# A change to a kernel

A Trainium2 kernel in raw Bass. Each change is traced through the code before it is run; then its result is given, and at the end why.

## The inputs

From the reference program:

~~~python
D_MODEL = 1024
BATCH = 1
SEQ = 256
DEPTH = 2
GRID_W = 64
CTX_LEN = 256
EPS = 1e-6
HEAD_DIM = 64
ATT_HEADS = D_MODEL // 128
ATT_KV_HEADS = ATT_HEADS // 4
ATT_GROUP = ATT_HEADS // ATT_KV_HEADS
WINDOW = 128
BLOCK = 128
ROPE_THETA = 10000.0
ATT_W = ATT_HEADS * HEAD_DIM
KV_W = ATT_KV_HEADS * HEAD_DIM
GLA_HEADS = D_MODEL // 256
GLA_DK = 64
GLA_DV = 64
GLA_LOWRANK = 16
GLA_TAU = 16.0
GLA_CHUNK = 64
GLA_KW = GLA_HEADS * GLA_DK
GLA_VW = GLA_HEADS * GLA_DV
CONV_CH = D_MODEL // 4
CONV_K = 3
MIX_W = ATT_W + GLA_VW + CONV_CH
IN_SIZES = (ATT_W, KV_W, KV_W, GLA_KW, GLA_KW, GLA_VW, GLA_VW, GLA_VW, GLA_LOWRANK, GLA_LOWRANK, CONV_CH, CONV_CH, CONV_CH)
IN_W = ATT_W + 2 * KV_W + 2 * GLA_KW + 3 * GLA_VW + 2 * GLA_LOWRANK + 3 * CONV_CH
D_FF = ((8 * D_MODEL // 3 + 127) // 128) * 128
N_EXPERTS = 8
TOP_K = 2
D_FF_EXPERT = D_FF // 2
N_DENSE = (DEPTH + 1) // 2
N_MOE = DEPTH // 2
kernel_name = 'hybrid_parallel_heads_dit_block'
F32 = jnp.float32
def setup_inputs(seed: int = 0) -> dict:
    key = jax.random.key(seed)
    ks = jax.random.split(key, 24)
    D = D_MODEL
    nrm = lambda k, shape, s: jax.random.normal(k, shape, F32) * s
    return {
        'x': nrm(ks[0], (BATCH, SEQ, D), 1.0),
        'c': nrm(ks[1], (BATCH, D), 1.0),
        'ctx': nrm(ks[2], (BATCH, CTX_LEN, D), 1.0),
        'c_ctx': nrm(ks[3], (D,), 1.0),
        'w_mod': nrm(ks[4], (DEPTH, D, 6 * D), 0.5 * D ** -0.5),
        'b_mod': nrm(ks[5], (DEPTH, 6 * D), 0.02),
        'norm1_g': 1.0 + nrm(ks[6], (DEPTH, D), 0.05),
        'norm2_g': 1.0 + nrm(ks[7], (DEPTH, D), 0.05),
        'w_in': nrm(ks[8], (DEPTH, D, IN_W), D ** -0.5),
        'w_out': nrm(ks[9], (DEPTH, MIX_W, D), MIX_W ** -0.5),
        'attn_sink': nrm(ks[10], (DEPTH, ATT_HEADS), 0.5),
        'gla_w2_f': nrm(ks[11], (DEPTH, GLA_LOWRANK, GLA_KW), GLA_LOWRANK ** -0.5),
        'gla_b_f': nrm(ks[12], (DEPTH, GLA_KW), 0.5),
        'gla_w2_b': nrm(ks[13], (DEPTH, GLA_LOWRANK, GLA_KW), GLA_LOWRANK ** -0.5),
        'gla_b_b': nrm(ks[14], (DEPTH, GLA_KW), 0.5),
        'gla_norm_g': 1.0 + nrm(ks[15], (DEPTH, GLA_DV), 0.05),
        'conv_w': nrm(ks[16], (DEPTH, CONV_K, CONV_CH), CONV_K ** -0.5),
        'ffn_w_gu': nrm(ks[17], (N_DENSE, D, 2 * D_FF), D ** -0.5),
        'ffn_w_down': nrm(ks[18], (N_DENSE, D_FF, D), D_FF ** -0.5),
        'router_w': nrm(ks[19], (N_MOE, D, N_EXPERTS), D ** -0.5),
        'expert_w_gu': nrm(ks[20], (N_MOE, N_EXPERTS, D, 2 * D_FF_EXPERT), D ** -0.5),
        'expert_w_down': nrm(ks[21], (N_MOE, N_EXPERTS, D_FF_EXPERT, D), D_FF_EXPERT ** -0.5),
        'final_norm_g': 1.0 + nrm(ks[22], (D,), 0.05),
    }
def setup_inputs(seed=0):
    import zlib
    import numpy as np
    out = dict(_drawn_inputs(seed))
    spreads = {}
    factors = {'attn_sink': 27.296, 'gla_norm_g': 3.801}
    for name, (base, spread) in spreads.items():
        noise = np.random.default_rng([zlib.crc32(name.encode()), seed]).standard_normal(out[name].shape)
        drawn = base * np.exp(spread * noise) if base else spread * noise
        out[name] = __import__('jax').numpy.asarray(drawn.astype(out[name].dtype))
    for name, factor in factors.items():
        out[name] = (out[name] * factor).astype(out[name].dtype)
    return out
~~~

## The kernel

This version passes the check below. Parts that the changes do not touch are left out, as marked.

~~~python
from contextlib import ExitStack
import numpy as np
import concourse.bass as bass
from concourse import mybir
F32 = mybir.dt.float32
F32R = mybir.dt.float32r
I32 = mybir.dt.int32
U32 = mybir.dt.uint32
ALU = mybir.AluOpType
ACT = mybir.ActivationFunctionType
AX = mybir.AxisListType
P = 128
D = 1024
KT = D // P
CTX, LAT = 256, 256
T = CTX + LAT
# ... lines 17 to 19 left out
HEADS, HD = 8, 64
AT = HEADS * HD // P
CH = 64
# ... lines 23 to 27 left out
NE = 8
MODT = 6 * D // P
# ... lines 30 to 37 left out
def build(nc, d, out):
    ctx = ExitStack()
    with ctx:
        def sb(name, shape, dt=F32, stack=ctx):
            return stack.enter_context(nc.sbuf_tensor(name, shape, dt))
# ... lines 43 to 45 left out
        xT = sb("xT", [P, KT, T])
        ident = sb("ident", [P, P])
# ... lines 48 to 54 left out
        iota = sb("iota", [P, NE])
# ... lines 56 to 67 left out
        router = sb("router", [P, KT, NE])
        mod = sb("mod", [P, LAYERS, 2 * MODT])
# ... lines 70 to 83 left out
        logits = sb("logits", [P, 2, NE])
        top = sb("top", [P, 2, 8])
        topi = sb("topi", [P, 2, 8], U32)
# ... lines 87 to 92 stand in the diff
        region.close()
        gtt = sb("gtt", [P, 2, GT, T])
        gqp = sb("gqp", [P, 2, GT, T])
# ... lines 96 to 98 left out
        region = ExitStack()
# ... lines 100 to 102 left out
        region.close()
        region = ExitStack()
        htm = sb("htm", [P, 2, D], F32, region)
# ... lines 106 to 128 stand in the diff
        lk = sb("lk", [P, GT, T], F32, region)
        lq = sb("lq", [P, GT, T], F32, region)
# ... lines 131 to 134 left out
        cx = sb("cx", [P, 2, 2, LAT + 2], F32, region)
# ... lines 136 to 145 left out
        region = ExitStack()
        outT = sb("outT", [P, KT, LAT], F32, region)
# ... lines 148 to 155 left out
        ps = ctx.enter_context(nc.psum_tensor("ps", [P, 8, 512], F32))
        def sem(name):
            return ctx.enter_context(nc.semaphore(name))
# ... lines 159 to 205 left out
        mixlo = sems("mixlo", LAYERS)
# ... lines 207 to 219 left out
        alo_ready = sems("alo_ready", LAYERS)
# ... lines 221 to 231 left out
        moe_const = sem("moe_const")
        sel_ready = sem("sel_ready")
        pos_done = sem("pos_done")
        passes_ready = sem("passes_ready")
        htm_done = sem("htm_done")
        htm_out = sem("htm_out")
        pair_ready = sem("pair_ready")
# ... lines 239 to 251 stand in the diff
        act_order = sem("act_order")
        dve_order = sem("dve_order")
        def pairs(n0, n1):
            return [("mod", n // (MODT // 2), n % (MODT // 2) * 2 + h) for n in range(n0, n1) for h in range(2)]
# ... lines 256 to 274 left out
        weights0 = [p for p, unit in enumerate(stream0) if unit[0] != "mod"]
# ... lines 276 to 318 left out
        def _(sp):
# ... lines 320 to 347 left out
            sp.wait_ge(passes_ready, 1)
# ... lines 349 to 400 left out
        def att_tiles(l):
            return [2, 3] if l else [2, 3, 0, 1]
# ... lines 403 to 409 left out
        def _(pe):
# ... lines 411 to 503 left out
            def gla(l):
                reads = list(gla_reads(l))
                n_u = n_at = n_o = 0
                for dr in range(2):
# ... lines 508 to 524 left out
                    for step, t in enumerate(gla_tiles(dr)):
# ... lines 526 to 529 left out
                        for c in range(2):
                            for h in range(4):
                                p, hh = h // 2, h % 2
                                mm = nc.tensor.matmul(
# ... lines 534 to 543 left out
                        for p in range(GT):
                            mm = nc.tensor.matmul(ps[:, n_at % 2, 2 * p * P:2 * (p + 1) * P],
# ... lines 546 to 564 left out
                        for ci, c in enumerate(gla_chunks(dr)):
                            for h in range(4):
                                p, hh = h // 2, h % 2
                                o0 = h * P + hh * CH
                                mm = nc.tensor.matmul(
# ... lines 570 to 573 left out
                        mm.then_inc(o_done[l], 1)
                        n_o += 1
                pe.wait_ge(o_out[l], n_o)
                for j in range(AT + 1):
                    src = aq[:, j, CTX:T] if j < AT else ak[:, CTX:T]
                    mm = nc.tensor.matmul(ps[:, j // 2, (j % 2) * LAT:(j % 2) * LAT + LAT], rot[:, :], src,
                                          start=True, stop=True)
                mm.then_inc(rot_done[l], 1)
# ... lines 582 to 585 left out
                for f in range(GT):
                    for n, t in enumerate(reads):
                        mm = nc.tensor.transpose(ps[:, 4 + f, t * P:(t + 1) * P],
                                                 gb[:, n // 2, (n % 2) * 256 + f * P:(n % 2) * 256 + (f + 1) * P],
                                                 ident[:, :])
                    mm.then_inc(yT_done[l], 1)
            def attention(l):
# ... lines 593 to 604 left out
                def turn(i):
                    if i == 1:
                        pe.wait_ge(mixlo[l], GT)
# ... lines 608 to 610 left out
                    for k in range(keys(i)):
                        mm = nc.tensor.transpose(ps[:, 3 + i % 2, k * P:(k + 1) * P],
                                                 prob[:, i % 3, k * P:(k + 1) * P], ident[:, :])
                    mm.then_inc(pT_done[l], 1)
                def pv(i):
                    n, h = i // HEADS, i % HEADS
                    pe.wait_ge(pT_out[l], i + 1)
                    if h == 0 and n >= 2:
                        pe.wait_ge(alo_ready[l], n - 1)
                    kv = CH * (h % 2)
                    for k in range(keys(i)):
                        mm = nc.tensor.matmul(ps[kv:kv + HD, 5 + n % 2, h // 2 * P:(h // 2 + 1) * P],
                                              vt[:, k, kv:kv + HD], probT[:, i % 2, k * P:(k + 1) * P],
                                              start=(k == 0), stop=(k == keys(i) - 1))
                    mm.then_inc(pv_done[l], 1)
# ... lines 626 to 636 left out
            def out_projection(l):
# ... lines 638 to 640 left out
                pe.wait_ge(mixlo[l], 4)
                pe.wait_ge(p_ready[l], HEADS * n_att)
                def attended(k):
                    if k < AT:
                        pe.wait_ge(alo_ready[l], n_att)
# ... lines 646 to 656 left out
            def ffn(l, v0, blocks):
                c0 = q_col(l)
                with pe.Fori(0, blocks) as i:
# ... lines 660 to 669 left out
                    for m in range(KT):
# ... lines 671 to 674 left out
                        if m >= 2:
                            pe.wait_ge(down_out[l], i * KT + m)
# ... lines 677 to 701 stand in the diff
                    pe.wait_ge(flo_ready[1], i * FJ + (j - 1))
# ... lines 703 to 708 stand in the diff
                with pe.Fori(0, n_pass) as i:
                    pe.wait_ge(hs_ready, i + 1)
                    for j in range(FJ):
                        for half in range(2):
# ... lines 713 to 716 left out
                            for kk in range(4):
# ... lines 718 to 720 left out
                                nc.tensor.matmul(o, hs_hi[:, k, :], wl, start=False, stop=False)
                                mm = nc.tensor.matmul(o, hs_lo[:, k, :], wh, start=False, stop=(k == KT - 1))
# ... lines 723 to 735 stand in the diff
                        s = v % H
                        for j, c, n, w in pieces[u]:
# ... lines 738 to 743 left out
                            mm = nc.tensor.matmul(o, elo[:, j, :], whi[:, s, w:w + n], start=False,
                                                  stop=(j == FJ - 1), skip_group_check=True)
                        mm.then_inc(split_used, 1)
# ... lines 747 to 756 stand in the diff
                    norm_sum(0, 2 * n - 4)
                    norm_sum(0, 2 * n - 3)
# ... lines 759 to 771 left out
            for k in range(KT):
                pe.wait_ge(hlo_done, KT * 3 + k + 1)
                for part in (hhi, hlo):
                    mm = nc.tensor.matmul(ps[0:NE, 7, 0:LAT], router[:, k, :], part[:, k, CTX:T].bitcast(F32),
                                          start=(k == 0 and part is hhi), stop=(k == KT - 1 and part is hlo))
            mm.then_inc(lgT_done, 1)
            for t in range(2):
                for k in range(KT):
                    for part in (hhi, hlo):
                        mm = nc.tensor.matmul(ps[:, 2 * t + k // 4, (k % 4) * P:(k % 4 + 1) * P],
                                              part[:, k, CTX + t * P:CTX + (t + 1) * P].bitcast(F32), ident[:, :],
                                              start=(part is hhi), stop=(part is hlo))
                mm.then_inc(htm_done, 1)
                if t == 0:
                    pe.wait_ge(lgT_out, 1)
                    for n in range(2):
                        mm = nc.tensor.transpose(ps[:, 7, n * NE:(n + 1) * NE], lgT[:, n * P:(n + 1) * P],
                                                 ident[0:NE, 0:NE])
                    mm.then_inc(lg_done, 1)
            pe.wait_ge(sel_ready, 1)
            pe.wait_ge(moe_const, 32)
# ... lines 793 to 798 left out
            pe.wait_ge(htm_out, 2)
# ... lines 800 to 803 left out
        def _(act):
            done = [0]
            def then(ins):
                done[0] += 1
                ins.then_inc(act_order, 1)
                act.wait_ge(act_order, done[0])
            act.dma_start(c_raw[:, :], d["c"]).then_inc(c_in, 16)
            act.dma_start(ident[:, :], d["ident"]).then_inc(ident_in, 16)
            act.dma_start(xT[:, :, :], d["x"]).then_inc(x_in, 16)
            def hi(v):
                split_hi(act, v, cols_of(v))
            def mod_rows(n):
                if n % 2:
# ... lines 817 to 820 left out
                    nc.scalar.activation(modrow[:, g % 2, :], ps[:, 7, :], ACT.Copy).then_inc(modrow_out, 1)
            def norm_squares(n, k):
# ... lines 823 to 826 left out
                nc.scalar.activation(sq[:, k % 2, c0:T], xT[:, k, c0:T], ACT.Square).then_inc(sq_ready, 1)
# ... lines 828 to 832 left out
            def norm_hi(n):
                c0 = first_col(n)
                for k in range(KT):
                    act.wait_ge(hf_ready, KT * n + k + 1)
                    nc.scalar.activation(hhi[:, k, c0:T], hf[:, k % 2, c0:T], ACT.Copy).then_inc(hhi_done, 1)
# ... lines 838 to 899 left out
            def gla(l):
                reads = list(gla_reads(l))
                n_o = 0
                for dr in range(2):
# ... lines 904 to 906 left out
                    for p in range(GT):
# ... lines 908 to 910 left out
                        for c in range(2):
                            rows = slice(c * CH, (c + 1) * CH)
                            ins = nc.scalar.activation(gkt[rows, :, c, p * P:(p + 1) * P],
                                                       ps[rows, 4 * dr + p, :].rearrange("p (t n) -> p t n", t=NTT),
                                                       ACT.Copy)
                        ins.then_inc(kt_out[l], 1)
# ... lines 917 to 919 left out
                    for step, t in enumerate(gla_tiles(dr)):
                        if l == 0:
                            mod_rows(PAIR_GLA + NTT * dr + step)
                        if t in reads:
                            act.wait_ge(o_done[l], n_o + 1)
                            nc.scalar.activation(
                                go[:, t, 256 * dr:256 * dr + 256].rearrange("p (g b n) -> p g b n", b=2, n=CH),
                                ps[:, 2 + n_o % 2, :].rearrange("p (g b n) -> p g b n", g=2, n=CH)[:, :, ::3, :],
                                ACT.Copy).then_inc(o_out[l], 1)
# ... lines 929 to 946 left out
            def attention(l):
# ... lines 948 to 957 left out
                for i in range(n_items + 4):
# ... lines 959 to 970 left out
                    if 2 <= i < n_items + 2:
# ... lines 972 to 975 left out
                        nc.scalar.activation(probT[:, j % 2, 0:keys(j) * P], ps[:, 3 + j % 2, 0:keys(j) * P],
                                             ACT.Copy).then_inc(pT_out[l], 1)
# ... lines 978 to 988 left out
            def ffn(l, v0, blocks):
                c0 = q_col(l)
                with act.Fori(0, blocks) as i:
                    for r in range(BLOCK):
# ... lines 993 to 999 left out
                        if r < 2 * FJ and r % 2 == 1:
                            act.wait_ge(fh_ready[l], i * FJ + (j + 1))
                            nc.scalar.activation(fhi[:, j, c0:T], hf[:, j % 2, c0:T], ACT.Copy
# ... lines 1003 to 1006 left out
            def slots_hi(i):
                act.wait_ge(gather_done, i + 1)
                nc.scalar.activation(hs_hi[:, :, :].rearrange("p k n -> p (k n)"),
                                     ps[:, 6:8, :].rearrange("p b n -> p (b n)"), ACT.Copy).then_inc(hs_half, 1)
            def act_hi(i, j):
                act.wait_ge(aT_done, i * FJ + (j + 1))
# ... lines 1013 to 1020 stand in the diff
                with act.Fori(0, n_pass) as i:
                    for r in range(BLOCK):
                        j = r // 2
                        if r < 2 * FJ and r % 2 == 1:
                            act.wait_ge(split_used, i * BLOCK + (v0 + r + 1))
                            if j >= 2:
                                act.wait_ge(fh_ready[1], i * FJ + (j - 1))
                            nc.scalar.activation(esg[:, j % 2, :], ps[:, j % 2, 0:P], ACT.Silu
                                                 ).then_inc(sg_ready[1], 1)
# ... lines 1030 to 1045 stand in the diff
            act.wait_ge(init_done, 1)
            for n in range(START_PAIRS):
                mod_rows(n)
# ... lines 1049 to 1067 left out
            act.wait_ge(mixlo[1], 4)
            act.wait_ge(alo_ready[1], len(att_tiles(1)))
            for dst, name in ((slots, "slots"), (before, "before")):
                act.dma_start(dst[:], d[name]).then_inc(moe_const, 16)
            out_projection(1)
            act.wait_ge(lgT_done, 1)
            nc.scalar.activation(lgT[:, :], ps[0:NE, 7, 0:LAT], ACT.Copy).then_inc(lgT_out, 1)
            for t in range(2):
# ... lines 1076 to 1081 stand in the diff
            for k in range(KT):
                norm_squares(4, k)
            norm_scale(4)
        @block.gpsimd
        def _(pool):
# ... lines 1087 to 1092 left out
            def ffn(l, blocks):
                c0 = q_col(l)
                with pool.Fori(0, blocks) as i:
                    for j in range(FJ):
# ... lines 1097 to 1102 stand in the diff
                    rows = slice(CH * (1 - n), CH * (2 - n))
                    for buf in (gqp[rows, n, :, :], gqb[rows, n, :, :], gkt[rows, :, n, :]):
                        ins = nc.gpsimd.memset(buf, 0.0)
                ins.then_inc(zeroed[l], 1)
                pool.wait_ge(y_ready[l], 1)
                for n in range(2):
                    ins = nc.gpsimd.memset(akz[CH * (1 - n):CH * (2 - n), n, :], 0.0)
                ins.then_inc(zeroed[l], 1)
            for name, dst in CONSTS(locals_=dict(
                    rot=rot, cos=cos, sin=sin, amask=amask, gmask=gmask, reset=reset, iota=iota, b_mod=b_mod,
# ... lines 1113 to 1115 left out
            norm_lo(0)
            zeros(0)
            norm_lo(1)
# ... lines 1119 to 1125 stand in the diff
            done = [0]
            def then(ins):
                done[0] += 1
                ins.then_inc(dve_order, 1)
                dve.wait_ge(dve_order, done[0])
# ... lines 1131 to 1133 left out
            def mods_in(n):
                for g in range(taken[0], n):
                    l, m = g // (MODT // 4), g % (MODT // 4)
                    dve.wait_ge(modT_done, g + 1)
                    then(V.tensor_reduce(modsum[:, g % 2, :].rearrange("p (m j) -> p m j", j=2),
                                         ps[:, MOD_BANK(g), :].rearrange("p (m s n) -> p m n s", m=4, s=4
                                                                         )[:, :, 0:2, :], AX.X, ALU.add))
                    V.tensor_tensor(mod[:, l, 8 * m:8 * m + 8], modsum[:, g % 2, :], b_mod[:, l, 8 * m:8 * m + 8],
                                    ALU.add).then_inc(mod_out, 1)
# ... lines 1143 to 1146 left out
            def make_gain(l, which):
                m0 = 2 * (KT + 3 * KT * which)
                then(V.scalar_tensor_tensor(gain[:, l, which, :], mod[:, l, m0:m0 + 2 * KT], 1.0,
                                            norm_g[:, l, which, :], ALU.add, ALU.mult))
            def kinds_of(c0):
                return [(0, 0, CTX), (1, CTX, T)] if c0 == 0 else [(1, CTX, T)]
            def norm_apply(n):
# ... lines 1154 to 1156 left out
                for k in range(KT):
# ... lines 1158 to 1160 left out
                    for kind, a, b in kinds_of(c0):
                        sh = 2 * (3 * KT * which + k) + kind
                        ins = V.tensor_scalar(hf[:, k % 2, a:b], xn[:, k % 2, a:b],
                                              gain[:, l, which, 2 * k + kind:2 * k + kind + 1],
                                              mod[:, l, sh:sh + 1], ALU.mult, ALU.add)
                        if kind == 1:
                            ins.then_inc(hf_ready, 1)
            def projection(l):
                c0 = q_col(l)
                for n, (kind, _l, f) in enumerate(PROJ_STAGE[l]):
# ... lines 1171 to 1175 left out
                    if kind == "fm" and SX <= f < AQ:
# ... lines 1177 to 1182 left out
                        V.tensor_tensor(cx[:, g, s0:2, 1:LAT + 1],
                                        ps[:, f % 2, c0:T].rearrange("p (s n) -> p s n", n=LAT),
                                        s_c[:, g, c0:T].rearrange("p (s n) -> p s n", n=LAT),
                                        ALU.mult).then_inc(cx_out[l], 1)
# ... lines 1187 to 1203 left out
            def logits_min(l, dr):
                for p in range(GT):
                    dve.wait_ge(abs_done[l], 2 * dr + p + 1)
                    ins = V.tensor_scalar(gt2[dr][:, p, :], ps[:, 2 + 2 * dr + p, :], gla_b[:, l, dr, p:p + 1], 0.0,
                                          ALU.add, ALU.min)
                    if p == GT - 1 and dr:
                        ins.then_inc(z_out[l], 1)
# ... lines 1211 to 1238 left out
            def queries(l, dr, dst):
                c0 = q_col(l)
                for n in range(2):
                    rows = slice(CH * n, CH * (n + 1))
                    ins = V.scalar_tensor_tensor(dst[rows, n, :, c0:T], gt1[dr][rows, :, c0:T], HD ** -0.5,
# ... lines 1244 to 1267 left out
            def gla(l):
# ... lines 1269 to 1271 left out
                for dr in range(2):
# ... lines 1273 to 1283 left out
                    for step, t in enumerate(gla_tiles(dr)):
# ... lines 1285 to 1295 left out
                        for ci, c in enumerate(gla_chunks(dr)):
                            for p in range(GT):
                                col = p * NCH + 2 * t + c
                                ins = V.scalar_tensor_tensor(
# ... lines 1300 to 1323 left out
                V.tensor_tensor(yv, o4[:, :, 0:256], o4[:, :, 256:512], ALU.add).then_inc(y_ready[l], 1)
            def attention(l):
# ... lines 1326 to 1339 left out
                for kv in range(2):
                    rows = slice(kv * HD, (kv + 1) * HD)
                    V.tensor_tensor(akz[rows, kv, CTX:T], rt1[rows, 0:LAT], rt2[rows, 0:LAT], ALU.add)
                    ins = V.tensor_copy(akz[rows, kv, 0:CTX], ak[rows, 0:CTX])
                ins.then_inc(akz_ready[l], 1)
                c0 = q_col(l)
                for f in range(GT):
                    dve.wait_ge(mixhi[l], f + 1)
                    V.scalar_tensor_tensor(hlo[:, AT + f, c0:T], ps[:, 4 + f, c0:T], gla_g[:, l:l + 1],
                                           hhi[:, AT + f, c0:T].bitcast(F32), ALU.mult, ALU.subtract
                                           ).then_inc(mixlo[l], 1)
                for f in range(2):
                    dve.wait_ge(mixhi[l], GT + f + 1)
                    V.tensor_tensor(hlo[:, AT + GT + f, c0:T], s_b[:, f, c0:T],
                                    hhi[:, AT + GT + f, c0:T].bitcast(F32), ALU.subtract).then_inc(mixlo[l], 1)
                def keys(i):
                    return 4 if tiles[i // HEADS] >= 2 else 2
                def tail(n):
                    dve.wait_ge(ahi_ready[l], n + 1)
                    t = tiles[n]
                    V.tensor_tensor(hlo[:, 0:AT, t * P:(t + 1) * P],
                                    ps[:, 5 + n % 2, :].rearrange("p (j n) -> p j n", j=AT),
                                    hhi[:, 0:AT, t * P:(t + 1) * P].bitcast(F32), ALU.subtract
                                    ).then_inc(alo_ready[l], 1)
                for i in range(n_items + 4):
                    if i >= 11 and i % 8 == 3:
                        tail((i - 11) // 8)
                    if i < n_items:
# ... lines 1368 to 1373 left out
                        V.tensor_scalar(negm[:, i:i + 1], mx[:, i:i + 1], -(HD ** -0.5), negsink[:, l, h:h + 1],
                                        ALU.mult, ALU.min).then_inc(negm_ready[l], 1)
                    if 1 <= i <= n_items:
# ... lines 1377 to 1380 left out
                        V.tensor_scalar(prob[:, j % 3, 0:keys(j) * P], prob[:, j % 3, 0:keys(j) * P],
                                        rden[:, j:j + 1], None, ALU.mult).then_inc(pn_ready[l], 1)
                    if l == 0 and 1 <= i <= n_items and i % 2 == 0:
                        mod_step(PAIR_ATT + i // 2 - 1)
            def out_projection(l):
# ... lines 1386 to 1393 left out
                for m in range(KT):
                    dve.wait_ge(split_used, v0 + m + 1)
                    for kind, a, b in kinds_of(c0):
                        g = 2 * (2 * KT + m) + kind
                        ins = V.scalar_tensor_tensor(xT[:, m, a:b], ps[:, m % 2, a:b], mod[:, l, g:g + 1],
                                                     xT[:, m, a:b], ALU.mult, ALU.add)
                        if kind == 1:
                            ins.then_inc(x_mixed[l], 1)
                    lo(v0 + m + H)
                norm_apply(2 * l + 1)
            def ffn(l, v0, blocks):
                c0 = q_col(l)
                dve.sem_inc(down_out[l], 1)
                with dve.Fori(0, blocks) as i:
                    for r in range(BLOCK):
                        if r < 2 * FJ and r % 2 == 1:
# ... lines 1410 to 1414 left out
                            V.tensor_tensor(hf[:, j % 2, c0:T], ps[:, 2 + j % 2, c0:T], sg[:, j % 2, c0:T],
                                            ALU.mult).then_inc(fh_ready[l], 1)
                        if r >= 2 * FJ:
                            m = r - 2 * FJ
                            dve.wait_ge(split_used, i * BLOCK + (v0 + r + 1))
                            for kind, a, b in kinds_of(c0):
                                g = 2 * (5 * KT + m) + kind
                                ins = V.scalar_tensor_tensor(xT[:, m, a:b], ps[:, 4 + m % 2, a:b],
                                                             mod[:, l, g:g + 1], xT[:, m, a:b],
                                                             ALU.mult, ALU.add)
                            ins.then_inc(down_out[l], 1)
# ... lines 1426 to 1431 stand in the diff
                                          ALU.is_equal)
                ins.then_inc(pair_ready, 1)
# ... lines 1434 to 1438 left out
                                ).then_inc(hs_ready, 1)
            def act_lo(i, j):
# ... lines 1441 to 1455 stand in the diff
                        j = r // 2
                        if r < 2 * FJ and r % 2 == 1:
                            dve.wait_ge(sg_ready[1], i * FJ + (j + 1))
                            if j >= 2:
                                dve.wait_ge(aT_done, i * FJ + (j - 1))
                            V.tensor_tensor(eact[:, j % 2, :], esg[:, j % 2, :], ps[:, j % 2, P:2 * P], ALU.mult
                                            ).then_inc(fh_ready[1], 1)
# ... lines 1463 to 1483 stand in the diff
            dve.wait_ge(const_in, 16 * N_CONST)
            then(V.tensor_scalar(negsink[:, :, :], sink[:, :, :], -1.0, None, ALU.mult))
# ... lines 1486 to 1500 left out
            norm_apply(2)
            projection(1)
# ... lines 1503 to 1511 stand in the diff
            for t in range(2):
                then(V.max(top[:, t, :], logits[:, t, :]))
                then(V.max_index(topi[:, t, :], top[:, t, :], logits[:, t, :]))
            then(V.tensor_copy(topf[:, :, :], topi[:, :, :]))
            V.tensor_tensor(gate2[:, :, 0:1], top[:, :, 1:2], top[:, :, 0:1], ALU.subtract).then_inc(topd_ready, 1)
            for t in range(2):
                then(V.tensor_scalar(sel0[:, t, :], iota[:, :], topf[:, t, 0:1], None, ALU.is_equal))
                then(V.tensor_scalar(sel[:, t, :], iota[:, :], topf[:, t, 1:2], None, ALU.is_equal))
            V.tensor_tensor(sel[:, :, :], sel[:, :, :], sel0[:, :, :], ALU.add).then_inc(sel_ready, 1)
            dve.wait_ge(sel_ready, 1)
            dve.wait_ge(tope_ready, 1)
            then(V.tensor_scalar(gate2[:, :, 2:3], gate2[:, :, 1:2], 1.0, None, ALU.add))
            then(V.reciprocal(gate2[:, :, 2:3], gate2[:, :, 2:3]))
# ... lines 1525 to 1541 stand in the diff
                then(V.tensor_scalar(posx[:, :, b * NE:(b + 1) * NE], sel0[:, :, :], -1.0 - P * b, None, ALU.add))
# ... lines 1543 to 1550 stand in the diff
                V.tensor_scalar(outT[:, k, :], xn[:, k % 2, CTX:T], final_g[:, k:k + 1], None,
                                ALU.mult).then_inc(out_ready, 1)
CONST_NAMES = ["b_mod", "norm_g", "sink", "rot", "cos", "sin", "amask", "gmask", "reset", "iota", "final_g",
# ... lines 1554 to 1557 left out
def _constants():
# ... lines 1559 to 1568 left out
    tok = np.arange(LAT)
    ang = np.concatenate([(tok // 64).astype(f32)[:, None] * inv, (tok % 64).astype(f32)[:, None] * inv], 1)
# ... lines 1571 to 1576 left out
    reset = np.broadcast_to((np.arange(T) % CH != 0).astype(f32), (P, T))
    return dict(slots=np.broadcast_to(np.arange(P, dtype=f32), (P, P)), before=(s < t).astype(f32),
                ident=np.eye(P, dtype=f32), rot=rot, cos=np.cos(ang), sin=np.sin(ang), amask=amask, gmask=gmask,
# ... lines 1580 to 1583 left out
def _layout(a):
# ... lines 1585 to 1596 left out
    pair = [h for j in range(AT) for h in (j, AT + j)]
# ... lines 1598 to 1647 left out
~~~

## The check

Each version is built for the chip and then run in the instruction-level simulator with its race detector on. The run must end, and the outputs must be finite and agree with the reference within bounds. A version can fail by a data race, a semaphore race, a deadlock, NaN or inf, wrong values, a read of memory that it has not written, or a refusal by the build. The simulator fills memory that was never written with NaN and refuses most reads of bytes that still belong to an earlier tile.

## Change 1, to the kernel above

~~~diff
--- before.py
+++ after.py
@@ -87,6 +87,8 @@
         topf = sb("topf", [P, 2, 8])
         gate2 = sb("gate2", [P, 2, 4])
         pick = sb("pick", [P, 2, 2, NE])
+        h_rows = nc.dram_tensor("h_rows", (2 * P, D), F32).ap()
+        y_rows = nc.dram_tensor("y_rows", (2 * NE * P, D), F32).ap()
         region = ExitStack()
         hhi = sb("hhi", [P, KT, T], F32R, region)
         hlo = sb("hlo", [P, KT, T], F32R, region)
@@ -106,23 +108,26 @@
         hs_hi = sb("hs_hi", [P, KT, P], F32R, region)
         hs_lo = sb("hs_lo", [P, KT, P], F32R, region)
         pair_in = sb("pair_in", [P, 2, P], F32, region)
-        pair_w = sb("pair_w", [P, 2, P], F32, region)
-        scat = sb("scat", [P, LAT], F32, region)
+        xg = sb("xg", [P, D], F32, region)
+        tok = sb("tok", [P, 2], F32, region)
+        slot_tok = sb("slot_tok", [P, 1], U32, region)
+        slot_at = sb("slot_at", [P, 2, 2], U32, region)
+        slot_f = sb("slot_f", [P, 4, 2, 2], F32, region)
+        wdiag = sb("wdiag", [P, 2, 2, P], F32, region)
+        back = sb("back", [P, 2, 2, D], F32, region)
         esg = sb("esg", [P, 2, P], F32, region)
         eact = sb("eact", [P, 2, P], F32, region)
         ehi = sb("ehi", [P, FJ, P], F32R, region)
         elo = sb("elo", [P, FJ, P], F32R, region)
         ys = sb("ys", [P, D], F32, region)
-        yacc = sb("yacc", [P, KT, LAT], F32, region)
         slots = sb("slots", [P, P], F32, region)
         before = sb("before", [P, P], F32, region)
         lgT = sb("lgT", [NE, LAT], F32, region)
         sel = sb("sel", [P, 2, NE], F32, region)
         sel0 = sb("sel0", [P, 2, NE], F32, region)
         posx = sb("posx", [P, 2, 2 * NE + 1], F32, region)
-        pickx = sb("pickx", [P, 2, 2 * NE], F32, region)
         count = sb("count", [P, 4], F32, region)
-        passes = sb("passes", [P, 2], I32, region)
+        passes = sb("passes", [P, 4], I32, region)
         region.close()
         region = ExitStack()
         la = sb("la", [CH, T], F32, region)
@@ -239,13 +244,20 @@
         gather_done = sem("gather_done")
         hs_half = sem("hs_half")
         hs_ready = sem("hs_ready")
-        pairw_ready = sem("pairw_ready")
-        scat_done = sem("scat_done")
-        scat_out = sem("scat_out")
+        tok_ready = sem("tok_ready")
+        tok_done = sem("tok_done")
+        slot_ready = sem("slot_ready")
+        zero_ready = sem("zero_ready")
+        y_zeroed = sem("y_zeroed")
+        rows_out = sem("rows_out")
+        xg_in = sem("xg_in")
+        ys_used = sem("ys_used")
+        at_ready = sem("at_ready")
+        back_in = sem("back_in")
+        diag_ready = sem("diag_ready")
         aT_done = sem("aT_done")
         ys_ready = sem("ys_ready")
-        sc_done = sem("sc_done")
-        y_added = sem("y_added")
+        sum_done = sem("sum_done")
         x_last = sem("x_last")
         out_ready = sem("out_ready")
         stored = sem("stored")
@@ -677,25 +689,29 @@
                         fm_tile(v, ps[:, 4 + m % 2, c0:T], lambda k: fhi[:, k, c0:T], lambda k: flo[:, k, c0:T],
                                 FJ, ready=(lambda k: pe.wait_ge(flo_ready[l], i * FJ + (k + 1))) if m == 0 else None
                                 ).then_inc(split_used, 1)
+            def slot_tokens(i):
+                pe.wait_ge(pair_ready, i + 1)
+                for t in range(2):
+                    mm = nc.tensor.matmul(ps[:, 6, 0:1], pair_in[:, t, :], tok[:, t:t + 1],
+                                          start=(t == 0), stop=(t == 1))
+                mm.then_inc(tok_done, 1)
             def gather(i):
-                pe.wait_ge(pair_ready, i + 1)
+                pe.wait_ge(xg_in, i * 16 + 16)
+                for k in range(KT):
+                    mm = nc.tensor.transpose(ps[:, 6 + k // 4, (k % 4) * P:(k % 4 + 1) * P],
+                                             xg[:, k * P:(k + 1) * P], ident[:, :])
+                mm.then_inc(gather_done, 1)
+            def rows_back():
+                pe.wait_ge(diag_ready, 4)
+                pe.wait_ge(back_in, 64)
                 for k in range(KT):
                     for t in range(2):
-                        mm = nc.tensor.matmul(ps[:, 6 + k // 4, (k % 4) * P:(k % 4 + 1) * P],
-                                              htm[:, t, k * P:(k + 1) * P], pair_in[:, t, :],
-                                              start=(t == 0), stop=(t == 1))
-                mm.then_inc(gather_done, 1)
-            def scatter(i, n):
-                if n == 0:
-                    pe.wait_ge(ys_ready, i + 1)
-                    pe.wait_ge(scat_out, i + 1)
-                if n >= 2:
-                    pe.wait_ge(y_added, i * 4 + (n - 1))
-                for f in range(2):
-                    mm = nc.tensor.matmul(ps[:, 6 + n % 2, f * LAT:(f + 1) * LAT],
-                                          ys[:, (2 * n + f) * P:(2 * n + f + 1) * P], scat[:, :],
-                                          start=True, stop=True)
-                mm.then_inc(sc_done, 1)
+                        for w in range(2):
+                            mm = nc.tensor.matmul(
+                                ps[:, k // 2, (k % 2) * LAT + t * P:(k % 2) * LAT + (t + 1) * P],
+                                back[:, t, w, k * P:(k + 1) * P], wdiag[:, t, w, :], start=(w == 0), stop=(w == 1))
+                    if k % 2:
+                        mm.then_inc(sum_done, 1)
             def turn_act(i, j):
                 pe.wait_ge(fh_ready[1], i * FJ + (j + 1))
                 if j >= 2:
@@ -703,6 +719,8 @@
                 nc.tensor.transpose(ps[:, 2 + j % 2, 0:P], eact[:, j % 2, :], ident[:, :]).then_inc(aT_done, 1)
             def experts():
                 v0 = V_FFN[1]
+                pe.wait_ge(tok_ready, 2)
+                slot_tokens(0)
                 gather(0)
                 pe.wait_ge(passes_ready, 1)
                 n_pass = pe.value_load(passes[0:1, 0:1], min_val=NE, max_val=2 * NE)
@@ -723,13 +741,8 @@
                             mm.then_inc(split_used, 1)
                         if j:
                             turn_act(i, j - 1)
-                        if 1 <= j <= 4:
-                            scatter(i, j - 1)
-                        if j == 6:
-                            pe.wait_ge(pairw_ready, i + 1)
-                            for t in range(2):
-                                mm = nc.tensor.transpose(ps[:, 6, t * P:(t + 1) * P], pair_w[:, t, :], ident[:, :])
-                            mm.then_inc(scat_done, 1)
+                        if j == 3:
+                            slot_tokens(i + 1)
                     for u in range(KT):
                         v = v0 + 2 * FJ + u
                         pe.wait_ge(lo_ready, i * BLOCK + (v + 1))
@@ -747,10 +760,8 @@
                         if u == 0:
                             turn_act(i, FJ - 1)
                         if u == 1:
-                            pe.wait_ge(scat_out, i + 2)
                             gather(i + 1)
-                for n in range(4):
-                    scatter(n_pass, n)
+                rows_back()
             for n in range(START_PAIRS):
                 mod_pair(n)
                 if 2 <= n < 2 + KT // 2:
@@ -1013,8 +1024,8 @@
                 nc.scalar.activation(ehi[:, j, :], ps[:, 2 + j % 2, 0:P], ACT.Copy).then_inc(fhi_ready[1], 1)
             def experts():
                 v0 = V_FFN[1]
-                act.sem_inc(ys_ready, 1)
-                act.sem_inc(scat_out, 1)
+                act.wait_ge(y_zeroed, 16)
+                act.sem_inc(ys_used, 16)
                 slots_hi(0)
                 act.wait_ge(passes_ready, 1)
                 n_pass = act.value_load(passes[0:1, 0:1], min_val=NE, max_val=2 * NE)
@@ -1030,16 +1041,16 @@
                             if j:
                                 act_hi(i, j - 1)
                         split_hi(act, v0 + r + H, DUNIT if 2 * FJ <= r + H < BLOCK else UNIT, i)
-                        if r == 13:
-                            act.wait_ge(scat_done, i + 1)
-                            nc.scalar.activation(scat[:, :], ps[:, 6, 0:LAT], ACT.Copy).then_inc(scat_out, 1)
                         if r == 2 * FJ:
                             act_hi(i, FJ - 1)
                         if r == 2 * FJ + 1:
                             slots_hi(i + 1)
                     act.wait_ge(split_used, i * BLOCK + (v0 + BLOCK))
+                    act.wait_ge(ys_used, i * 16 + 16)
                     nc.scalar.activation(ys[:, :], ps[:, 4:6, :].rearrange("p b n -> p (b n)"), ACT.Copy
                                          ).then_inc(ys_ready, 1)
+                    act.wait_ge(ys_ready, i + 1)
+                    act.dma_start(y_rows[bass.ds(i * P, P), :], ys[:, :]).then_inc(ys_used, 16)
             act.wait_ge(c_in, 16)
             nc.scalar.activation(c_act[:, :, :], c_raw[:, :].rearrange("p (k j) -> p k j", j=2), ACT.Silu
                                  ).then_inc(c_done, 1)
@@ -1076,6 +1087,8 @@
                 act.wait_ge(htm_done, t + 1)
                 nc.scalar.activation(htm[:, t, :], ps[:, 2 * t:2 * t + 2, :].rearrange("p b n -> p (b n)"), ACT.Copy
                                      ).then_inc(htm_out, 1)
+                act.wait_ge(htm_out, t + 1)
+                act.dma_start(h_rows[t * P:(t + 1) * P, :], htm[:, t, :]).then_inc(rows_out, 16)
             act.wait_ge(topd_ready, 1)
             nc.scalar.activation(gate2[:, :, 1:2], gate2[:, :, 0:1], ACT.Exp).then_inc(tope_ready, 1)
             experts()
@@ -1097,6 +1110,25 @@
                         pool.wait_ge(fhi_ready[l], i * FJ + (j + 1))
                         nc.gpsimd.tensor_tensor(flo[:, j, c0:T], hf[:, j % 2, c0:T], fhi[:, j, c0:T].bitcast(F32),
                                                 ALU.subtract).then_inc(flo_ready[l], 1)
+            def experts():
+                with_rows = bass.IndirectOffsetOnAxis(slot_tok[:, 0:1], 0)
+                def fetch(count):
+                    pool.wait_ge(rows_out, 32)
+                    pool.wait_ge(slot_ready, count)
+                    nc.gpsimd.indirect_dma_start(xg[:, :], None, h_rows[:, :], with_rows).then_inc(xg_in, 16)
+                fetch(1)
+                pool.wait_ge(passes_ready, 1)
+                n_end = pool.value_load(passes[0:1, 2:3], min_val=NE + 2, max_val=2 * NE + 2)
+                n_stored = pool.value_load(passes[0:1, 3:4], min_val=16 * (NE + 1), max_val=16 * (2 * NE + 1))
+                with pool.Fori(2, n_end) as n:
+                    fetch(n)
+                pool.wait_ge(at_ready, 1)
+                pool.wait_ge(ys_used, n_stored)
+                for t in range(2):
+                    for w in range(2):
+                        nc.gpsimd.indirect_dma_start(back[:, t, w, :], None, y_rows[:, :],
+                                                     bass.IndirectOffsetOnAxis(slot_at[:, t, w:w + 1], 0)
+                                                     ).then_inc(back_in, 16)
             def zeros(l):
                 projected(pool, l)
                 for n in range(2):
@@ -1119,7 +1151,14 @@
             ffn(0, 2)
             norm_lo(2)
             zeros(1)
+            pool.wait_ge(mixlo[1], 4)
+            pool.wait_ge(alo_ready[1], len(att_tiles(1)))
+            nc.gpsimd.memset(back[:, 0, 0, :], 0.0).then_inc(zero_ready, 1)
+            pool.wait_ge(zero_ready, 1)
+            nc.gpsimd.dma_start(y_rows[NE * P:2 * NE * P, :].rearrange("(p a) n -> p a n", p=P),
+                                back[:, 0, 0:1, :].broadcast_to([P, NE, D])).then_inc(y_zeroed, 16)
             norm_lo(3)
+            experts()
         @block.vector
         def _(dve):
             V = nc.vector
@@ -1426,6 +1465,22 @@
                         b = v0 + r + H
                         cols = DUNIT if 2 * FJ <= r + H < BLOCK else UNIT
                         split_lo(dve, b, cols, i)
+            def rows_of_tokens():
+                f = slot_f
+                then(V.tensor_tensor(pick[:, :, :, :], pick[:, :, :, :],
+                                     sel0[:, :, :].rearrange("p t (o e) -> p t o e", o=1
+                                                             ).broadcast_to([P, 2, 2, NE]), ALU.mult))
+                then(V.tensor_reduce(f[:, 0, :, :], pick[:, :, :, :], AX.X, ALU.add))
+                then(V.tensor_scalar(f[:, 1, :, :], f[:, 0, :, :], P + 0.5, float((NE - 1) * P),
+                                     ALU.is_gt, ALU.mult))
+                then(V.scalar_tensor_tensor(f[:, 2, :, :], topf[:, :, 0:2], float(P), f[:, 0, :, :],
+                                            ALU.mult, ALU.add))
+                then(V.scalar_tensor_tensor(f[:, 3, :, :], f[:, 2, :, :], -1.0, f[:, 1, :, :], ALU.add, ALU.add))
+                V.tensor_copy(slot_at[:, :, :], f[:, 3, :, :]).then_inc(at_ready, 1)
+                for t in range(2):
+                    for w in range(2):
+                        V.tensor_scalar(wdiag[:, t, w, :], ident[:, :], gate2[:, t, 2 + w:3 + w], None, ALU.mult
+                                        ).then_inc(diag_ready, 1)
             def pair(i):
                 for t in range(2):
                     ins = V.tensor_scalar(pair_in[:, t, :], slots[:, :], posx[:, t, bass.ds(i, 1)], None,
@@ -1441,15 +1496,16 @@
                 dve.wait_ge(fhi_ready[1], i * FJ + (j + 1))
                 V.tensor_tensor(elo[:, j, :], ps[:, 2 + j % 2, 0:P], ehi[:, j, :].bitcast(F32), ALU.subtract
                                 ).then_inc(flo_ready[1], 1)
-            def add(i, n):
-                dve.wait_ge(sc_done, i * 4 + (n + 1))
-                y = yacc[:, 2 * n:2 * n + 2, :].rearrange("p f n -> p (f n)")
-                V.tensor_tensor(y, y, ps[:, 6 + n % 2, :], ALU.add).then_inc(y_added, 1)
+            def slots_of(i):
+                dve.wait_ge(tok_done, i + 1)
+                V.tensor_copy(slot_tok[:, 0:1], ps[:, 6, 0:1]).then_inc(slot_ready, 1)
             def experts():
                 v0 = V_FFN[1]
                 dve.wait_ge(moe_const, 32)
                 pair(0)
+                slots_of(0)
                 slots_lo(0)
+                rows_of_tokens()
                 n_pass = dve.value_load(passes[0:1, 0:1], min_val=NE, max_val=2 * NE)
                 with dve.Fori(0, n_pass) as i:
                     for r in range(BLOCK):
@@ -1463,21 +1519,14 @@
                             if j:
                                 act_lo(i, j - 1)
                         split_lo(dve, v0 + r + H, DUNIT if 2 * FJ <= r + H < BLOCK else UNIT, i)
-                        if r in (3, 5, 7, 9):
-                            add(i, (r - 3) // 2)
+                        if r == 3:
+                            pair(i + 1)
                         if r == 9:
-                            for t in range(2):
-                                ins = V.tensor_scalar(pair_w[:, t, :], slots[:, :], posx[:, t, bass.ds(i, 1)],
-                                                      pickx[:, t, bass.ds(i, 1)], ALU.is_equal, ALU.mult)
-                            ins.then_inc(pairw_ready, 1)
-                            pair(i + 1)
+                            slots_of(i + 1)
                         if r == 2 * FJ:
                             act_lo(i, FJ - 1)
                         if r == 2 * FJ + 1:
                             slots_lo(i + 1)
-                for n in range(4):
-                    add(n_pass, n)
-                dve.wait_ge(y_added, n_pass * 4 + 4)
             then(V.memset(ps[:, 7, :], 0.0))
             then(V.memset(ones[:, :], 1.0))
             V.memset(epsc[:, :], EPS).then_inc(init_done, 1)
@@ -1503,9 +1552,11 @@
             gla(1)
             attention(1)
             out_projection(1)
-            then(V.memset(yacc[:, :, :], 0.0))
-            then(V.memset(ys[:, :], 0.0))
-            then(V.memset(scat[:, :], 0.0))
+            dve.wait_ge(moe_const, 32)
+            then(V.tensor_reduce(slot_f[:, 0, 0, 0:1], before[:, :], AX.X, ALU.add))
+            for t in range(2):
+                V.tensor_scalar(tok[:, t:t + 1], slot_f[:, 0, 0, 0:1], -1.0, float(P - 1 + t * P), ALU.mult, ALU.add
+                                ).then_inc(tok_ready, 1)
             then(V.memset(posx[:, :, :], -1.0))
             dve.wait_ge(lg_done, 1)
             then(V.tensor_copy(logits[:, :, :], ps[:, 7, 0:2 * NE].rearrange("p (t e) -> p t e", t=2)))
@@ -1525,17 +1576,15 @@
             then(V.tensor_tensor(gate2[:, :, 3:4], gate2[:, :, 1:2], gate2[:, :, 2:3], ALU.mult))
             for t in range(2):
                 for w in range(2):
-                    then(V.tensor_scalar(pick[:, t, w, :], iota[:, :], topf[:, t, w:w + 1],
-                                         gate2[:, t, 2 + w:3 + w], ALU.is_equal, ALU.mult))
-                for b in range(2):
-                    then(V.tensor_tensor(pickx[:, t, b * NE:(b + 1) * NE], pick[:, t, 0, :], pick[:, t, 1, :],
-                                         ALU.add))
+                    then(V.tensor_scalar(pick[:, t, w, :], iota[:, :], topf[:, t, w:w + 1], None, ALU.is_equal))
             dve.wait_ge(pos_done, 1)
             then(V.tensor_reduce(count[:, 0:1], ps[:, 6, 2 * NE:3 * NE], AX.X, ALU.max))
             then(V.tensor_scalar(count[:, 1:2], count[:, 0:1], P + 0.5, 1.0, ALU.is_gt, ALU.add))
             then(V.tensor_scalar(count[:, 2:3], count[:, 1:2], float(NE), None, ALU.mult))
             then(V.tensor_copy(passes[:, 0:1], count[:, 2:3]))
-            V.tensor_copy(passes[:, 1:2], count[:, 1:2]).then_inc(passes_ready, 1)
+            then(V.tensor_copy(passes[:, 1:2], count[:, 1:2]))
+            then(V.tensor_scalar(passes[:, 2:3], count[:, 2:3], 2.0, None, ALU.add))
+            V.tensor_scalar(passes[:, 3:4], count[:, 2:3], 16.0, 16.0, ALU.mult, ALU.add).then_inc(passes_ready, 1)
             then(V.scalar_tensor_tensor(sel0[:, :, :], ps[:, 6, 0:2 * NE].rearrange("p (t e) -> p t e", t=2), 1.0,
                                         sel[:, :, :], ALU.add, ALU.mult))
             for b in range(2):
@@ -1543,8 +1592,9 @@
             experts()
             for m in range(KT):
                 g = 2 * (5 * KT + m) + 1
-                V.scalar_tensor_tensor(xT[:, m, CTX:T], yacc[:, m, :], mod[:, 1, g:g + 1], xT[:, m, CTX:T],
-                                       ALU.mult, ALU.add).then_inc(x_last, 1)
+                dve.wait_ge(sum_done, m // 2 + 1)
+                V.scalar_tensor_tensor(xT[:, m, CTX:T], ps[:, m // 2, (m % 2) * LAT:(m % 2 + 1) * LAT],
+                                       mod[:, 1, g:g + 1], xT[:, m, CTX:T], ALU.mult, ALU.add).then_inc(x_last, 1)
             dve.wait_ge(rs_ready, 4 + 1)
             for k in range(KT):
                 then(V.tensor_tensor(xn[:, k % 2, CTX:T], xT[:, k, CTX:T], rs[:, CTX:T], ALU.mult))
~~~

### Trace

1. Hunks in order.
- DRAM scratch `h_rows` (256×1024) and `y_rows` (2048×1024).
- MoE region: `pair_w`, `scat`, `yacc`, `pickx` go; `xg`, `tok`, `slot_tok`, `slot_at`, `slot_f`, `wdiag`, `back` come; `passes` widens to 4.
- Semaphores: scatter set replaced by `tok_*`, `slot_ready`, `zero_ready`, `y_zeroed`, `rows_out`, `xg_in`, `ys_used`, `at_ready`, `back_in`, `diag_ready`, `sum_done`.
- PE: `slot_tokens` (bank 6, column 0), `gather` transposes `xg` into banks 6–7, `rows_back` writes banks 0–3.
- ACT: stores `ys` to `y_rows`, `htm` to `h_rows`.
- Pool: zeroes half of `y_rows`, gathers `xg` and `back`.
- DVE: `rows_of_tokens`, `slots_of`, `tok`, two more `passes` columns, final update reads banks 0–3.

2. Space. Removed per partition: 1024+1024+8192+128 = 10368 B. Added: 4096+8+4+16+64+2048+16384+8 = 22628 B. Net growth is about 12 KiB; the other allocations are left out, so no total can be formed.

3. `tok`. `before=(s < t)` gives row sum 127−p if s is the partition (its definition is left out). `-1*(127-p) + 127 + 128t` = p+128t, the token index. `slot_f[:,0,0,0:1]` is read by the two `tok` writes and rewritten in `rows_of_tokens`, after `slots_of(0)` waits on `tok_done`, which follows `pe.wait_ge(tok_ready, 2)`. That wait orders the overwrite.

4. Bank 6 before the loop. DVE reads `ps[:, 6, 0:2 * NE]` into `sel0`, with `then`, before `pair(0)`. `slot_tokens(0)` waits `pair_ready` ≥ 1. Pool's fetch waits `slot_ready` ≥ 1, and `gather(0)` waits `xg_in` ≥ 16, so DVE's read of `ps[:, 6, 0:1]` is finished before the transposes. An empty slot sums to 0 and fetches token 0: finite and in bounds.

5. Bank 6 in the loop. Does `slot_tokens(i+1)` at j==3 hit an unread gather? Trip i starts with `pe.wait_ge(hs_ready, i + 1)`, raised by `slots_lo` (body mostly left out), so banks 6–7 are drained. `gather(i+1)` at u==1 waits `xg_in` ≥ 16(i+2), which follows `slots_of(i+1)`. The chain holds on each trip.

6. Fetch counts. `passes[2]` = n_pass+2, so `Fori(2, n_end)` runs n = 2…n_pass+1; with `fetch(1)` that is n_pass+1 fetches for gathers 0…n_pass. With n_pass = 8: last wait `xg_in` ≥ 144, nine fetches give 144. Can fetch n overwrite `xg` early? It needs `slot_ready` ≥ n, hence `tok_done` ≥ n, a matmul issued after `gather(n-2)`; the Trainium skill, "PSUM — Partial Sum Buffer", states that matmuls start and complete in program order. Only one fetch is in flight on `xg_in` at a time. `slot_tok` is rewritten by `slots_of(i+1)`, after `tok_done` ≥ i+2, after `gather(i)` waited for the previous fetch to land. Closed by those waits.

7. `pair_in`. `pair(i+1)` now sits at r==3. Its last reader `slot_tokens(i)` was waited for in `slots_of(i)` on DVE. `slot_tokens(i+1)` waits `pair_ready` ≥ i+2. Deadlock? DVE at r==3 needs `sg_ready` j=1 only, which ACT supplies after PE's j==1 matmuls. DVE at r==9 needs `tok_done`, issued at j==3. No cycle.

8. `ys_used`. ACT adds 16 after `y_zeroed` ≥ 16. Trip 0 waits 16, stores, value 32; trip 1 waits 32; last trip i=7 waits 128, ends at 144. Each store is issued only after the previous one's full count, so each wait has one meaning. `passes[3]` = 16·8+16 = 144 matches. `ys_ready` lost its pre-increment, and `i + 1` matches one increment per trip.

9. Banks 4–5. The removed `scatter(i, 0)` carried `pe.wait_ge(ys_ready, i + 1)`, meaning (with the pre-increment) that ACT's copy of trip i−1 had left banks 4–5. The new code has no PE wait on `ys_ready`. Does anything else order trip i+1's down matmuls after the copy of trip i? `turn_act(i+1, j)` waits `flo_ready[1]`, DVE's `act_lo` waits `fhi_ready[1]`, raised by `act_hi(i+1, ·)`. Before that, ACT runs `act.wait_ge(ys_ready, i + 1)`, the copy's completion. The chain ACT → DVE → PE reaches PE at j ≥ 2, ahead of u=0. The new wait closes it.

10. `rows_back` banks 0–3. It waits `back_in` ≥ 64, the full total of four DMAs, after `ys_used` ≥ n_stored, after ACT's final copy. DVE's last reads: bank j%2 (`eact`, waited by `turn_act`) and `act_lo` on banks 2/3, whose `elo` the down matmuls consume (wait lines left out). Per bank, groups t=0,1 and k%2 open and close in sequence. `sum_done` fires per bank, and DVE reads bank m//2 while PE is on later banks. No shared bank.

11. Slot index. `sel0` = (pos+1)·sel; `posx` = sel0−1−128b. `f0` = pos+1 for choice w. Row = 128e+pos, plus 896 when pos+1 > 128.5: (e+8)·128+(pos−128). That equals pass i = b·8+e, row i·128+slot. Maximum 2047. Every indexed row lies in a stored pass. Rows 1024–2047 are zeroed, rows 0–1023 are always stored.

12. DVE neighbours. `V.tensor_copy(slot_at…)` follows a `then`. `wdiag` reads `gate2[2:4]`, written under `then`. The `tok` writes touch separate columns. `passes[0:1, 0:1]` was written under `then`; Pool waits `passes_ready`, raised by the column-3 write, after column 2's `then`.

13. The memset of `back[:, 0, 0, :]`. The region aliases earlier ones. Pool waits `mixlo[1]` ≥ 4 and `alo_ready[1]` ≥ 2, the waits ACT uses before loading `slots` and `before`. But `back` is a different, 16 KiB range, and `slots`/`before` now move about 12 KiB later. Offsets: `htm` 8 KiB, `hs_*` 8 KiB, `pair_in` 1 KiB, `xg` 4 KiB, small tiles, `wdiag` 2 KiB, so `back` starts near 23 KiB. Could it overlap something live in the out-projection or norm 3 (`hf`, `sq`, `xn`)? If it aliases only GLA, attention and conv tiles, those two waits cover their last reads: `s_b` through `mixlo`, `probT` through `pv_done` → `ahi_ready` → `alo_ready`. The passing code zeroed `yacc`, `ys`, `scat` only after `out_projection(1)`. The region layouts are left out, so this stays open on the printed lines.

14. `back[:,0,0]` reuse. The zero DMA reads it; the later gather writes it after `ys_used` ≥ n_stored, which follows ACT's `y_zeroed` wait. The source repeats (step 0), which the Trainium skill, "DMA: Bandwidth & Descriptors", allows; the destination names each row once. Stores to rows ≥ 1024 also follow `y_zeroed`.

15. `rows_out`. Two DMAs share it and Pool waits for 32, the full total. Pool's `tensor`-free tail touches no PSUM. Indirect DMAs issue from GpSimd, as that page requires.

16. Weighing. No fault is certain on the printed lines. Counts agree for trips 0, 1 and the last. The riskiest new access is the early memset and the shifted MoE tiles aliasing earlier regions, closed as far as visible by `pool.wait_ge(mixlo[1], 4)` and `pool.wait_ge(alo_ready[1], …)`. Next come 12 KiB of growth and the dropped `ys_ready` wait, closed by `act.wait_ge(ys_ready, i + 1)`. The forecast is a pass, with a race from aliasing or a build refusal as the residual risks.

Verdict before the run: it passes the check (chance of passing: 60 in 100).

### Result

The version passed the check. It also gave the right result on a Trainium2 chip.

## Why change 1 passed

A near version failed with a data race:

~~~text
PsumBankConflict: PSUM bank conflict (core 0): DVE READ(ps) and the earlier PE WRITE(ps) both use PSUM bank 0, partitions 0-31, and nothing orders them: the earlier instruction is PE instruction #7143 and engine DVE is only synchronized with PE instructions through #7139.
Prior Instruction I-5832 :  PE Matmult out=[dt.float32@ps_set+384:[[4096, 128], [1, 128]]] in=[dt.float32@wdiag_set+384:[[512, 128], [1, 128]], dt.float32@back_set+3200:[[4096, 128], [1, 128]]] start_tensor_calc=False stop_tensor_calc=True tile_size=(128, 128) tile_position=(0, 0)  update:S[sum_done]++1
[cut]
~~~

From that version to this one:

~~~diff
--- before.py
+++ after.py
@@ -248,4 +248,6 @@
         tok_done = sem("tok_done")
         slot_ready = sem("slot_ready")
+        zero_ready = sem("zero_ready")
+        y_zeroed = sem("y_zeroed")
         rows_out = sem("rows_out")
         xg_in = sem("xg_in")
@@ -709,5 +711,6 @@
                                 ps[:, k // 2, (k % 2) * LAT + t * P:(k % 2) * LAT + (t + 1) * P],
                                 back[:, t, w, k * P:(k + 1) * P], wdiag[:, t, w, :], start=(w == 0), stop=(w == 1))
-                    mm.then_inc(sum_done, 1)
+                    if k % 2:
+                        mm.then_inc(sum_done, 1)
             def turn_act(i, j):
                 pe.wait_ge(fh_ready[1], i * FJ + (j + 1))
@@ -1022,4 +1025,5 @@
             def experts():
                 v0 = V_FFN[1]
+                act.wait_ge(y_zeroed, 16)
                 act.sem_inc(ys_used, 16)
                 slots_hi(0)
@@ -1148,4 +1152,10 @@
             norm_lo(2)
             zeros(1)
+            pool.wait_ge(mixlo[1], 4)
+            pool.wait_ge(alo_ready[1], len(att_tiles(1)))
+            nc.gpsimd.memset(back[:, 0, 0, :], 0.0).then_inc(zero_ready, 1)
+            pool.wait_ge(zero_ready, 1)
+            nc.gpsimd.dma_start(y_rows[NE * P:2 * NE * P, :].rearrange("(p a) n -> p a n", p=P),
+                                back[:, 0, 0:1, :].broadcast_to([P, NE, D])).then_inc(y_zeroed, 16)
             norm_lo(3)
             experts()
@@ -1583,5 +1593,5 @@
             for m in range(KT):
                 g = 2 * (5 * KT + m) + 1
-                dve.wait_ge(sum_done, m + 1)
+                dve.wait_ge(sum_done, m // 2 + 1)
                 V.scalar_tensor_tensor(xT[:, m, CTX:T], ps[:, m // 2, (m % 2) * LAT:(m % 2 + 1) * LAT],
                                        mod[:, 1, g:g + 1], xT[:, m, CTX:T], ALU.mult, ALU.add).then_inc(x_last, 1)
~~~

The weakest place is the hand-over of PSUM banks 0–3 from `rows_back` to the final update of `xT`. Bank `k // 2` holds two results: columns 0–255 for even k, 256–511 for odd k.

`if k % 2:` raises `sum_done` once per bank, on its eighth and last matmul. `dve.wait_ge(sum_done, m // 2 + 1)` waits 1, 1, 2, 2, 3, 3, 4, 4. DVE reads a bank only after PE has finished with it.

The near version incremented after every k and waited `m + 1`. The read for m=0 was then ordered only after k=0's four matmuls. The message names a PE write to bank 0 at +384, which is 256+128: k=1, t=1. It has `stop_tensor_calc=True`, so w=1. DVE was synchronized through #7139, and the write is #7143, four matmuls later. The DVE read is cut from the message. It is m=0, columns 0–255: the only other read of bank 0 in this loop, m=1, waited for 2, which this very write raises. The other lines that differ zero rows 1024–2047 of `y_rows` and touch no PSUM.

The columns are disjoint, yet the rule is per bank. The Trainium skill, "PSUM — Partial Sum Buffer", states that two engines on one bank and quadrant collide even at different addresses, raising an error and corrupting reads. The message applies the same rule. In the kernel before the change this loop read no PSUM: it read `yacc` in SBUF, after a wait on `y_added`.

The trace in hindsight. The forecast was right. Step 10 decided it: `sum_done` fires per bank and DVE reads bank m//2 afterwards. Step 7 is false in one word: at r==3 DVE needs more than `sg_ready`, since `act_lo(i, 0)` first waits on `fhi_ready[1]`. That count follows `turn_act(i, 0)`, which PE issues at j==1, so this wait closes no cycle. Step 16 named the early memset as the main risk and did not list this hand-over. The near run broke at the hand-over; it had no such memset, so it says nothing about that risk.

Steps 2, 3, 5, 10 and 13 rested partly on left-out lines. These were the space total, the axis of `s`, the body of `slots_lo`, the waits on `elo`, and the region layouts. The pass settles the space, the token index and the aliasing of `back` for these inputs. A second round of passes, with n_pass = 16, is not shown to have run.

To carry over. When two matmul results share one PSUM bank and quadrant in different columns, and PE does not wait for the reader between them, check that the reading engine's wait is met only by the increment on the bank's last matmul or on a later matmul, not on its own half.
